# A change to a kernel

A Trainium2 kernel in raw Bass. Each change is traced through the code before it is run; then its result is given, and at the end why.

## The inputs

From the reference program:

~~~python
D_MODEL = 1024
BATCH = 1
SEQ = 256
DEPTH = 2
DEC_BATCH = 8
DEC_SEQ = 4
PAST_LEN = 2048
PAGE_SIZE = 128
CHUNK = 128
N_GROUPS_A = 8
D_A = 1024
GROUP_A = D_A // N_GROUPS_A
D_B = 1024
CONV_W = 3
D_PLE = 256
N_KEYS = 128
N_EXPERTS = N_KEYS * N_KEYS
PEER_HEADS = 8
D_QUERY = 256
D_HALF = D_QUERY // 2
TOPK = 16
PEER_BLOCK = 256
EPS = 1e-6
D_IN = 2 * D_A + 3 * D_B + 2 * D_MODEL
kernel_name = 'hybrid_gmlp_shortconv_peer_decoder_step'
_drawn_inputs = setup_inputs
def setup_inputs(seed: int = 0) -> dict:
    key = jax.random.key(seed)
    ks = jax.random.split(key, 32)
    f32 = jnp.float32
    nrm = lambda k, s, sc: (jax.random.normal(k, s, f32) * sc).astype(f32)
    gain = lambda k, s: 1.0 + 0.02 * jax.random.normal(k, s, f32)
    return {
        'x_prompt': nrm(ks[0], (BATCH, SEQ, D_MODEL), 1.0),
        'x_sample': nrm(ks[1], (DEC_BATCH, DEC_SEQ, D_MODEL), 1.0),
        'state_conv': nrm(ks[2], (DEPTH, DEC_BATCH, CONV_W - 1, D_B), 1.0),
        'p_prompt': nrm(ks[3], (DEPTH, BATCH, SEQ, D_PLE), 1.0),
        'p_sample': nrm(ks[4], (DEPTH, DEC_BATCH, DEC_SEQ, D_PLE), 1.0),
        'ln1': gain(ks[5], (DEPTH, D_MODEL)),
        'w_in': nrm(ks[6], (DEPTH, D_MODEL, D_IN), D_MODEL ** -0.5),
        'ln_v': gain(ks[7], (DEPTH, D_A)),
        'w_s': nrm(ks[8], (DEPTH, N_GROUPS_A, CHUNK, CHUNK), CHUNK ** -0.5),
        'b_s': gain(ks[9], (DEPTH, N_GROUPS_A, CHUNK)),
        'conv_w': nrm(ks[10], (DEPTH, CONV_W, D_B), CONV_W ** -0.5),
        'w_a': nrm(ks[11], (DEPTH, D_A, D_MODEL), D_A ** -0.5),
        'w_b': nrm(ks[12], (DEPTH, D_B, D_MODEL), D_B ** -0.5),
        'w_o': nrm(ks[13], (DEPTH, D_MODEL, D_MODEL), D_MODEL ** -0.5),
        'ln2': gain(ks[14], (DEPTH, D_MODEL)),
        'w_q': nrm(ks[15], (DEPTH, D_MODEL, PEER_HEADS * D_QUERY), D_MODEL ** -0.5),
        'k1': nrm(ks[16], (DEPTH, N_KEYS, D_HALF), D_HALF ** -0.5),
        'k2': nrm(ks[17], (DEPTH, N_KEYS, D_HALF), D_HALF ** -0.5),
        'u_tab': nrm(ks[18], (DEPTH, N_EXPERTS, D_MODEL), D_MODEL ** -0.5),
        'v_tab': nrm(ks[19], (DEPTH, N_EXPERTS, D_MODEL), PEER_HEADS ** -0.5),
        'ln3': gain(ks[20], (DEPTH, D_MODEL)),
        'w_pg': nrm(ks[21], (DEPTH, D_MODEL, D_MODEL), D_MODEL ** -0.5),
        'w_ple': nrm(ks[22], (DEPTH, D_PLE, D_MODEL), D_PLE ** -0.5),
        'ln_f': gain(ks[23], (D_MODEL,)),
    }
def setup_inputs(seed=0):
    import zlib
    import numpy as np
    out = dict(_drawn_inputs(seed))
    spreads = {}
    factors = {'ln3': 19.532, 'ln_f': 8.435}
    for name, (base, spread) in spreads.items():
        noise = np.random.default_rng([zlib.crc32(name.encode()), seed]).standard_normal(out[name].shape)
        drawn = base * np.exp(spread * noise) if base else spread * noise
        out[name] = __import__('jax').numpy.asarray(drawn.astype(out[name].dtype))
    for name, factor in factors.items():
        out[name] = (out[name] * factor).astype(out[name].dtype)
    return out
~~~

## The kernel

This version passes the check below. Parts that the changes do not touch are left out, as marked.

~~~python
import concourse.bass as bass
from concourse import mybir
from contextlib import ExitStack
P = 128
DEPTH = 2
D = 1024
C = D // P
SEQ, DEC_B, DEC_S = 256, 8, 4
DEC = DEC_B * DEC_S
T = SEQ + DEC
CHUNK = 128
GROUPS = 8
HEADS = 8
KEYS = 128
TOPK = 16
D_PLE = 256
CP = D_PLE // P
EPS = 1e-6
TT = 96
NT = T // TT
ROUTES = NT * HEADS
EXT = 2 + SEQ + DEC_B * (2 + DEC_S)
SEGS = ["v", "u", "c", "x", "b", "ga", "gb"]
Q_A = 14
Q_B = 16
Q_O = 18
Q_Q = 20
Q_U = 24
Q_V = Q_U + KEYS // 4
Q_PLE = Q_V + KEYS // 4
Q_PG = Q_PLE + 1
QUADS = Q_PG + 2
UNITS = 4 * QUADS
U_MIX = 12
GROUP = 4
N_GROUPS = T // GROUP
PER_QUAD = N_GROUPS // U_MIX
U_ONLY = 3
U_TOP = KEYS // 4 - U_ONLY - U_MIX
N_FINE = 4 * (U_TOP + U_ONLY)
E_MIX = 4 * (U_TOP + U_ONLY)
EVACS = UNITS - KEYS
NORMS = 4
SQUARES = 4 * C
LATE_FIRST = [4, 5, 6, 7, 0, 1, 2, 3]
PREPS = 8 * C + CP
T_OPS = 4 * C
X_UPS = 2 * C
F32 = mybir.dt.float32
F32R = mybir.dt.float32r
U32 = mybir.dt.uint32
ALU = mybir.AluOpType
ACT = mybir.ActivationFunctionType
AX = mybir.AxisListType
LOWEST = -3.0e38
def hybrid_trunk(nc, stream, x_in, pe_in, conv_in, gains_in, ws_in, ws_blk_in, bias_in, keys_in,
                 y_out, conv_out, v_out):
    ctx = ExitStack()
    with ctx:
        def sb(name, shape, dt, where=ctx):
            return where.enter_context(nc.sbuf_tensor(name, shape, dt))
        def sem(name):
            return ctx.enter_context(nc.semaphore(name))
# ... lines 64 to 69 left out
        iota = sb("iota", [P, P], F32)
        ident = sb("ident", [P, P], F32)
        ones = sb("ones", [P, P], F32)
        eps = sb("eps", [P, 1], F32)
        spare = sb("spare", [P, 1], F32)
        routeT = sb("routeT", [P, 3, T], F32)
        hot1 = sb("hot1", [P, 4, P], F32)
        hot2 = sb("hot2", [P, 4, P], F32)
        act_u = sb("act_u", [P, 2, T], F32)
# ... lines 79 to 92 left out
        after = sb("after", [P, C, 2 + 2 * DEC_B], F32, mixer)
        taps = sb("taps", [P, 3, C], F32, mixer)
        mixer.close()
        routing = ExitStack()
        scores = sb("scores", [TT, ROUTES, 2, KEYS], F32, routing)
        row = sb("row", [TT, 4, KEYS], F32, routing)
        best = sb("best", [TT, 4, TOPK], F32, routing)
        besti = sb("besti", [TT, 4, TOPK], U32, routing)
        bestf = sb("bestf", [TT, 4, TOPK], F32, routing)
        hit = sb("hit", [TT, 4, TOPK, TOPK], F32, routing)
        top = sb("top", [TT, 2, TOPK], F32, routing)
        pick = sb("pick", [TT, 2, TOPK], U32, routing)
        pick2 = sb("pick2", [TT, 4, TOPK], U32, routing)
        pickf = sb("pickf", [TT, 4, TOPK], F32, routing)
        route = sb("route", [TT, 3, ROUTES, TOPK], F32, routing)
        total = sb("total", [TT, ROUTES], F32, routing)
        routing.close()
        front.close()
        mat = sb("mat", [P, KEYS, T], F32)
        sq = ext[:, :, 0:T]
        keys = z[:, 5 * C, 0:2 * KEYS].rearrange("p (h k) -> p h k", h=2)
        cut = hit[:, 0:2, :, :].rearrange("p r (h a) b -> p (r h) (a b)", h=2)
        cand = hit[:, 2:4, :, :]
        cand2 = row[:, :, :].rearrange("p (r h) (a b) -> p r (h a) b", r=2, b=TOPK)
        ps = ctx.enter_context(nc.psum_tensor("ps", [P, 8, 512], F32))
        x_keep = nc.dram_tensor("x_keep", (P, C * T), F32, kind="Internal").ap()
        raw_in = [sem(f"raw_in{j}") for j in range(4)]
        hi = sem("hi")
        lo = sem("lo")
# ... lines 122 to 125 left out
        evac = sem("evac")
        passed = sem("passed")
# ... lines 128 to 157 left out
        sc_ok = sem("sc_ok")
        sc_in = sem("sc_in")
# ... lines 160 to 163 left out
        rT_in = sem("rT_in")
        hot_ok = sem("hot_ok")
        g_ok = sem("g_ok")
        g_used = sem("g_used")
        au_used = sem("au_used")
        m_hi = sem("m_hi")
        m_lo = sem("m_lo")
        block = ctx.enter_context(nc.Block())
        def flat(ap):
            return ap.rearrange("p a b -> p (a b)")
        def sample(ap):
            return ap.rearrange("p c (b s) -> p c b s", b=DEC_B)
        def unit_ap(tensor, k):
            return tensor[:, bass.ds(k, 1), :].rearrange("p o n -> p (o n)")
        @block.sync
        def _(sp):
# ... lines 180 to 183 left out
            for j in range(4):
                sp.dma_start(raw[:, j, :], quads[j, 0]).then_inc(raw_in[j], 16)
            with sp.Fori(1, DEPTH * QUADS) as q:
                free = [sp.snap(q * 4 + (j - 3)) for j in range(4)]
# ... lines 188 to 191 left out
            for j in range(2):
                sp.wait_ge(lo, DEPTH * UNITS + (j - 3))
                sp.dma_start(raw[:, j, :], quads[j, 0]).then_inc(raw_in[j], 16)
        @block.gpsimd
        def _(pool):
# ... lines 197 to 201 left out
            def sum_chunks(n, order=range(C)):
                acc = sq[:, order[0], :]
                for k in range(1, C):
                    pool.wait_ge(sq_ok, n + k + 1)
                    a = pool.tensor_tensor(acc, acc, sq[:, order[k], :], ALU.add)
                    if k < C - 1:
                        pool.drain()
                a.then_inc(sum_ok, 1)
            with pool.Fori(0, DEPTH) as L:
# ... lines 211 to 251 left out
                for k, at in enumerate((16, 24, 0)):
                    for c in range(C):
                        w = taps[:, k, c:c + 1]
                        pool.tensor_scalar(z[:, at + c, 0:SEQ], ext[:, c, k:k + SEQ], w, None, ALU.mult)
                        pool.tensor_scalar(z[:, at + c, SEQ:T].rearrange("p (b s) -> p b s", b=DEC_B),
                                           sample(ext[:, :, 2 + SEQ:EXT])[:, c, :, k:k + DEC_S], w, None, ALU.mult)
                pool.drain().then_inc(cx_ok, 1)
                pool.wait_ge(cx_ok, L + 1)
                pool.sem_inc(passed, 1)
                pool.dma_start(conv_out[bass.ds(L, 1)].rearrange("o p c s -> (o p) (c s)"),
                               flat(after[:, :, :])).then_inc(out_c, 16)
                pool.tensor_tensor(z[:, 16:24, :], z[:, 16:24, :], z[:, 24:32, :], ALU.add)
                pool.drain()
                pool.tensor_tensor(z[:, 16:24, :], z[:, 16:24, :], z[:, 0:8, :], ALU.add)
                pool.drain()
                pool.wait_ge(evac, L * EVACS + (4 + 4 * 10))
                pool.sem_inc(passed, 1)
                pool.tensor_tensor(z[:, 32:40, :], z[:, 32:40, :], z[:, 16:24, :], ALU.mult).then_inc(conv_ok, 1)
                pool.wait_ge(t_ok, L * T_OPS + 3 * C)
                pool.sem_inc(passed, 1)
                pool.dma_start(keys[:, :, :], keys_in[bass.ds(L, 1)].rearrange("o p h k -> (o p) h k")
                               ).then_inc(keys_got, 16)
                sum_chunks(L * SQUARES + 2 * C)
                pool.wait_ge(evac, L * EVACS + (4 + 4 * Q_Q))
                pool.sem_inc(passed, 1)
                pool.dma_start(x_keep, flat(x[:, :, :])).then_inc(kept, 16)
                pool.wait_ge(lo, L * UNITS + 4 * Q_U + 2)
                pool.sem_inc(passed, 1)
                pool.sem_inc(lo_half, 2)
                def lower(k, lo_col, hi_col):
                    return pool.tensor_tensor(w_lo[:, k % 2, lo_col:hi_col], raw[:, k, lo_col:hi_col],
                                              w_hi[:, k % 2, lo_col:hi_col].bitcast(F32), ALU.subtract)
                with pool.Fori(0, U_TOP + U_ONLY) as i:
                    for j in range(4):
                        pool.wait_ge(hi_half, L * N_FINE + i * 4 + (j + 1))
                        lower((j + 2) % 4, 0, D // 2).then_inc(lo_half, 1)
                        pool.wait_ge(hi, L * UNITS + i * 4 + (4 * Q_U + j + 3))
                        lower((j + 2) % 4, D // 2, D).then_inc(lo, 1)
                with pool.Fori(Q_V - U_MIX, Q_V) as q:
                    for j in range(4):
                        pool.wait_ge(hi, L * UNITS + q * 4 + (j + 3))
                        lower((j + 2) % 4, 0, D).then_inc(lo, 1)
                pool.wait_ge(au_used, L * (4 * U_MIX) + (4 * U_MIX + 2))
                pool.sem_inc(passed, 1)
                pool.dma_start(act_u[:, :, :], pe_in[bass.ds(L, 1)].rearrange("o p c t -> (o p) c t")
                               ).then_inc(pe_got, 16)
                pool.wait_ge(m_lo, L * KEYS + C)
                pool.sem_inc(passed, 1)
                pool.dma_start(flat(x[:, :, :]), x_keep).then_inc(back, 16)
                sum_chunks(L * SQUARES + 3 * C, LATE_FIRST)
            sum_chunks(DEPTH * SQUARES)
# ... lines 303 to 311 left out
        def _(act):
            for _ in range(4):
                act.nop().then_inc(evac, 1)
            act.wait_ge(const_dve, 3)
            def squares(c):
                act.activation(sq[:, c, :], x[:, c, :], ACT.Square).then_inc(sq_ok, 1)
            act.wait_ge(gains_got, 16)
            for c in range(C):
                act.wait_ge(x_got[c // 2], 16)
                act.activation(h_hi[:, c, :], x[:, c, :], ACT.Copy, scale=gains[:, 0, 0, c:c + 1]).then_inc(op_hi, 1)
            for j in range(2):
                act.wait_ge(raw_in[j], 16)
                act.activation(w_hi[:, j, :], raw[:, j, :], ACT.Copy).then_inc(hi, 1)
            for c in range(C):
                squares(c)
            with act.Fori(0, DEPTH) as L:
                q0 = act.snap(L * QUADS)
                u0 = act.snap(L * UNITS)
                def split(q, j):
                    act.wait_ge(raw_in[j], (q0 + q) * 16 + 16)
                    act.activation(w_hi[:, j % 2, :], raw[:, j, :], ACT.Copy).then_inc(hi, 1)
                def segment(q_first, quads, evacuate):
                    with act.Fori(0, quads) as i:
                        for j in range(4):
                            act.wait_ge(mm, u0 + i * 4 + (4 * q_first + j + 1))
                            evacuate(i, j).then_inc(evac, 1)
                            split(i + (q_first + (j + 2) // 4), (j + 2) % 4)
                def fine_segment(first, quads):
                    with act.Fori(first, first + quads) as i:
                        for j in range(4):
                            k = (j + 2) % 4
                            act.wait_ge(mm_half, L * N_FINE + i * 4 + (j + 1))
                            act.wait_ge(raw_in[k], (q0 + i) * 16 + (16 * (Q_U + (j + 2) // 4) + 16))
                            act.activation(w_hi[:, k % 2, 0:D // 2], raw[:, k, 0:D // 2], ACT.Copy
                                           ).then_inc(hi_half, 1)
                            act.wait_ge(mm, u0 + i * 4 + (4 * Q_U + j + 1))
                            act.activation(w_hi[:, k % 2, D // 2:D], raw[:, k, D // 2:D], ACT.Copy
                                           ).then_inc(hi, 1)
                            act.activation(unit_ap(mat, i * 4 + j), ps[:, j, 0:T], ACT.Gelu_apprx_tanh
                                           ).then_inc(evac, 1)
                def bring_table(func):
                    act.activation(spare[:, :], eps[:, :], func)
                def mean_root(n):
                    bring_table(ACT.Sqrt)
                    act.wait_ge(ss_ok, L * NORMS + n)
                    act.activation(root[:, :], ps[:, 4, 0:T], ACT.Sqrt, bias=eps[:, 0:1],
                                   scale=1.0 / D).then_inc(rt_ok, 1)
                def upper(dst, src, scale=1.0):
                    act.activation(dst, src, ACT.Copy, scale=scale).then_inc(op_hi, 1)
                def gain(kind, c):
                    return gains[:, :, :, :].rearrange("p l k c -> p (l k c)")[:, bass.ds(L * (8 * C) + kind * C + c, 1)]
                def emptied(n):
                    act.wait_ge(evac, L * EVACS + (n + 5))
                def to_z(first, func):
                    def evacuate(i, j):
                        return act.activation(unit_ap(z, i * 4 + (first + j)), ps[:, j, 0:T], func)
                    return evacuate
                def step(q, j):
                    act.wait_ge(mm, u0 + q * 4 + (j + 1))
                    split(q + (j + 2) // 4, (j + 2) % 4)
                def gelu(n):
                    emptied(n)
                    return act.activation(unit_ap(z, n), unit_ap(z, n), ACT.Gelu_apprx_tanh)
# ... lines 375 to 444 left out
                for g in range(ROUTES // 2):
                    act.wait_ge(sc_ok, L * (ROUTES // 2) + (g + 1))
                    act.activation(scores[:, 2 * g:2 * g + 2, :, :].rearrange("p a b k -> p (a b k)"),
                                   ps[0:TT, 4 + g % 4, :], ACT.Copy).then_inc(sc_in, 1)
                act.wait_ge(kept, L * 16 + 16)
                bring_table(ACT.Gelu_apprx_tanh)
                fine_segment(0, U_TOP)
                act.wait_ge(top_ok, L + 1)
                act.activation(route[:, 2, :, :], route[:, 2, :, :], ACT.Exp).then_inc(ex_ok, 1)
                bring_table(ACT.Gelu_apprx_tanh)
                fine_segment(U_TOP, U_ONLY)
                with act.Fori(0, U_MIX) as i:
                    for j in range(4):
                        step(i + (Q_U + U_TOP + U_ONLY), j)
                        act.wait_ge(au_used, L * (4 * U_MIX) + i * 4 + (j + 1))
                        act.activation(act_u[:, j % 2, :], ps[:, j, 0:T], ACT.Gelu_apprx_tanh).then_inc(evac, 1)
                def mat_upper(e, j):
                    act.activation(h_hi[:, j, :], unit_ap(mat, e), ACT.Copy).then_inc(m_hi, 1)
                act.wait_ge(g_used, L * N_GROUPS + (N_GROUPS + 2))
                for j in range(3):
                    mat_upper(j, j)
                act.wait_ge(au_used, L * (4 * U_MIX) + (4 * U_MIX + 2))
                act.sem_inc(passed, 1)
                with act.Fori(0, KEYS // 4 - 1) as i:
                    for j in range(4):
# ... lines 470 to 478 left out
                def gained(k):
                    act.wait_ge(x_up, L * X_UPS + (C + k + 1))
                    upper(b_hi[:, LATE_FIRST[k], :], x[:, LATE_FIRST[k], :], gain(3, LATE_FIRST[k]))
# ... lines 482 to 485 left out
                for j in range(4):
                    step(Q_PLE, j)
                    for c in (2 * j, 2 * j + 1):
                        a = act.activation(z[:, c, :], ps[:, 4 + c % 4, 0:T], ACT.Copy)
                    a.then_inc(evac, 1)
                    for k in (2 * j, 2 * j + 1):
                        if j < 2:
# ... lines 493 to 495 left out
                def sigmoid(c):
                    emptied(4 * (Q_PG - KEYS // 4) + c)
                    act.activation(z[:, 8 + c, :], z[:, 8 + c, :], ACT.Sigmoid).then_inc(sig, 1)
                def next_operand(c):
                    act.wait_ge(x_up, L * X_UPS + (2 * C + c + 1))
                    upper(h_hi[:, c, :], x[:, c, :], gain(7, c))
                    squares(c)
# ... lines 503 to 514 left out
            act.wait_ge(ss_ok, DEPTH * NORMS + 1)
            act.activation(root[:, :], ps[:, 4, 0:T], ACT.Sqrt, bias=eps[:, 0:1], scale=1.0 / D).then_inc(rt_ok, 1)
        @block.vector
        def _(dve):
            dve.memset(ones[:, :], 1.0).then_inc(const_dve, 1)
            dve.memset(ident[:, :], 1.0).then_inc(const_dve, 1)
            dve.memset(eps[:, :], EPS).then_inc(const_dve, 1)
            for _ in range(2):
                dve.nop().then_inc(au_used, 1)
                dve.nop().then_inc(g_used, 1)
            dve.wait_ge(gains_got, 16)
            dve.sem_inc(x_up, C)
# ... lines 527 to 531 left out
            for j in range(2):
                dve.wait_ge(hi, j + 1)
                dve.tensor_tensor(w_lo[:, j, :], raw[:, j, :], w_hi[:, j, :].bitcast(F32),
                                  ALU.subtract).then_inc(lo, 1)
            dve.wait_ge(const_pool, 2)
            with dve.Fori(0, DEPTH) as L:
                u0 = dve.snap(L * UNITS)
                def split(q, j):
                    dve.wait_ge(hi, u0 + q * 4 + (j + 1))
                    dve.tensor_tensor(w_lo[:, j % 2, :], raw[:, j, :], w_hi[:, j % 2, :].bitcast(F32),
                                      ALU.subtract).then_inc(lo, 1)
                def ahead(q, j):
                    split(q + (j + 2) // 4, (j + 2) % 4)
                def segment(q_first, quads):
                    dve.sem_inc(passed, 1)
                    with dve.Fori(0, quads) as i:
                        for j in range(4):
                            ahead(i + q_first, j)
                def gain(kind, c):
                    return gains[:, :, :, :].rearrange("p l k c -> p (l k c)")[:, bass.ds(L * (8 * C) + kind * C + c, 1)]
                def evacuated(quads):
                    dve.wait_ge(evac, L * EVACS + (4 + 4 * quads))
                def inverse_root(n):
                    dve.wait_ge(rt_ok, L * NORMS + n)
                    dve.reciprocal(root[:, :], root[:, :])
                    dve.drain()
                def normalised(kind, c, src):
                    dve.scalar_tensor_tensor(out=unit_ap(t_op, c), in0=unit_ap(src, c), scalar=gain(kind, c),
                                             in1=root[:, :], op0=ALU.mult, op1=ALU.mult).then_inc(t_ok, 1)
                def lower(n, c, hi_of, lo_of, src):
                    dve.wait_ge(op_hi, L * PREPS + n + 1)
                    dve.tensor_tensor(unit_ap(lo_of, c), unit_ap(src, c), unit_ap(hi_of, c).bitcast(F32),
                                      ALU.subtract).then_inc(op_lo, 1)
                def lower_scaled(n, c, kind, hi_of, lo_of):
                    dve.wait_ge(op_hi, L * PREPS + n + 1)
                    dve.scalar_tensor_tensor(out=lo_of[:, c, :], in0=x[:, c, :], scalar=gain(kind, c),
                                             in1=hi_of[:, c, :].bitcast(F32), op0=ALU.mult, op1=ALU.subtract
                                             ).then_inc(op_lo, 1)
                def evacuate(q, j, dst, factor):
                    dve.wait_ge(mm, u0 + q * 4 + (j + 1))
                    dve.tensor_tensor(dst, ps[:, j, 0:T], factor, ALU.mult).then_inc(evac, 1)
# ... lines 573 to 623 left out
                for c in range(C):
                    dve.wait_ge(mm, u0 + (4 * Q_O + c + 1))
                    dve.tensor_tensor(x[:, c, :], x[:, c, :], ps[:, c % 4, 0:T], ALU.add).then_inc(evac, 1)
                    ahead(Q_O + c // 4, c % 4)
                    lower_scaled(5 * C + c, c, 2, b_hi, b_lo)
# ... lines 629 to 642 left out
                for j in range(4):
                    evacuate(Q_Q + 3, j, z[:, 12 + j, :], root[:, :])
                    ahead(Q_Q + 3, j)
                def top16(pairs):
                    for dst, idx, src, spare in pairs:
                        dve.max(dst[:, 0:8], src)
                    dve.drain()
                    for dst, idx, src, spare in pairs:
                        dve.match_replace(spare, dst[:, 0:8], src, LOWEST)
                        dve.max_index(idx[:, 0:8], dst[:, 0:8], src)
                    dve.drain()
                    for dst, idx, src, spare in pairs:
                        dve.max(dst[:, 8:16], spare)
                    dve.drain()
                    for dst, idx, src, spare in pairs:
                        dve.max_index(idx[:, 8:16], dst[:, 8:16], spare)
                    dve.drain()
                def choose(pair):
                    grid = [TT, 2, TOPK, TOPK]
                    dve.tensor_copy(row[:, :, :].rearrange("p h k -> p (h k)"),
                                    scores[:, bass.ds(pair * 2, 2), :, :].rearrange("p r h k -> p (r h k)"))
                    dve.drain()
                    top16([(best[:, h, :], besti[:, h, :], row[:, h, :], cut[:, h, :]) for h in range(4)])
                    dve.tensor_copy(bestf[:, :, :], besti[:, :, :])
                    by_route = best[:, :, :].rearrange("p (r h) k -> p r h k", h=2)
                    dve.tensor_tensor(cand[:, :, :, :], by_route[:, :, 0, :].unsqueeze(3).to_broadcast(grid),
                                      by_route[:, :, 1, :].unsqueeze(2).to_broadcast(grid), ALU.add)
                    dve.drain()
                    top16([(top[:, r, :], pick[:, r, :], flat(cand[:, r, :, :]), flat(cand2[:, r, :, :]))
                           for r in range(2)])
                    ranks = pick2[:, :, :].rearrange("p (r h) k -> p r h k", h=2)
                    dve.tensor_scalar(ranks[:, :, 0, :], pick[:, :, :], 4, None, ALU.logical_shift_right)
                    dve.tensor_scalar(ranks[:, :, 1, :], pick[:, :, :], 15, None, ALU.bitwise_and)
                    dve.drain()
                    dve.tensor_copy(pickf[:, :, :], pick2[:, :, :])
                    for r in range(2):
                        dve.tensor_scalar(route[:, 2, bass.ds(pair * 2 + r, 1), :].rearrange("p o k -> p (o k)"),
                                          top[:, r, :], top[:, r, 0:1], None, ALU.subtract)
                    dve.drain()
                    grid = [TT, 4, TOPK, TOPK]
                    dve.tensor_tensor(hit[:, :, :, :], pickf[:, :, :].unsqueeze(3).to_broadcast(grid),
                                      iota[0:TT, 0:TOPK].unsqueeze(1).unsqueeze(1).to_broadcast(grid),
                                      ALU.is_equal)
                    dve.drain()
                    dve.tensor_tensor(hit[:, :, :, :], hit[:, :, :, :],
                                      bestf[:, :, :].unsqueeze(2).to_broadcast(grid), ALU.mult)
                    dve.drain()
                    for r in range(2):
                        dve.tensor_reduce(route[:, 0:2, bass.ds(pair * 2 + r, 1), :].rearrange(
                            "p h o k -> p h (o k)"), hit[:, 2 * r:2 * r + 2, :, :], AX.X, ALU.add)
                dve.wait_ge(sc_in, L * (ROUTES // 2) + ROUTES // 2)
                dve.sem_inc(passed, 1)
                with dve.Fori(0, ROUTES // 2) as pair:
                    choose(pair)
                dve.drain().then_inc(top_ok, 1)
                before = KEYS - -(-4 * (3 * TOPK + 1) * ROUTES // (4 * T)) - 1
                dve.memset(mat[:, E_MIX:before, :], 1.0)
                dve.wait_ge(ex_ok, L + 1)
                dve.tensor_reduce(total[:, :], route[:, 2, :, :], AX.X, ALU.add)
                dve.drain()
                dve.reciprocal(total[:, :], total[:, :])
                dve.drain()
                dve.tensor_tensor(route[:, 2, :, :], route[:, 2, :, :],
                                  total[:, :].unsqueeze(2).to_broadcast([TT, ROUTES, TOPK]), ALU.mult)
                dve.drain().then_inc(rt_w, 1)
                dve.wait_ge(rT_ok, L + 1)
                for k in range(3):
                    dve.tensor_copy(routeT[:, k, :], ps[:, 4 + k, 0:T])
                dve.drain().then_inc(rT_in, 1)
                def one_hots(g, half):
                    k = 2 * half
                    grid = [P, 2, P]
                    dve.tensor_tensor(hot2[:, k:k + 2, :], iota[:, :].unsqueeze(1).to_broadcast(grid),
                                      routeT[:, 1, bass.ds(g * GROUP + k, 2)].unsqueeze(2).to_broadcast(grid),
                                      ALU.is_equal)
                    for t in (k, k + 1):
                        h = dve.tensor_scalar(hot1[:, t, :], iota[:, :], routeT[:, 0, bass.ds(g * GROUP + t, 1)],
                                              routeT[:, 2, bass.ds(g * GROUP + t, 1)], ALU.is_equal, ALU.mult)
                    h.then_inc(hot_ok, 1)
                def spread(i, last=False):
                    tile_after = {1: 0, 3: 1, 4: 2, 5: 3}
                    tiles = 0
                    for k in range(PER_QUAD):
                        g = i * PER_QUAD + k
                        for half in range(2):
                            dve.wait_ge(g_ok, 2 * (L * N_GROUPS + g) + (half + 1))
                            if not (last and k == PER_QUAD - 1):
                                one_hots(g + 1, half)
                        dve.wait_ge(au_used, L * (4 * U_MIX) + i * 4 + (tiles + 2))
                        part = mat[:, :, bass.ds(g * GROUP, GROUP)]
                        dve.tensor_tensor(part, part, ps[:, 4 + k % 2, :].rearrange("p (k e) -> p e k", k=GROUP),
                                          ALU.mult).then_inc(g_used, 1)
                        if k in tile_after:
                            j = tile_after[k]
                            dve.wait_ge(evac, L * EVACS + i * 4 + (4 * (Q_U + U_TOP + U_ONLY) + 5 + j))
                            dve.wait_ge(g_used, L * N_GROUPS + g + 3)
                            tile = unit_ap(mat, i * 4 + (E_MIX + j))
                            dve.tensor_tensor(tile, tile, act_u[:, j % 2, :], ALU.mult).then_inc(au_used, 1)
                            tiles += 1
                dve.memset(mat[:, before:KEYS, :], 1.0)
                evacuated(Q_U + U_TOP + U_ONLY)
                one_hots(0, 0)
                one_hots(0, 1)
# ... lines 746 to 749 left out
                def mat_lower(e, j):
                    dve.wait_ge(m_hi, L * KEYS + e + 1)
                    dve.tensor_tensor(h_lo[:, j, :], unit_ap(mat, e), h_hi[:, j, :].bitcast(F32),
                                      ALU.subtract).then_inc(m_lo, 1)
                for j in range(3):
                    mat_lower(j, j)
                dve.wait_ge(lo, u0 + 4 * Q_V + 2)
                dve.sem_inc(passed, 1)
                with dve.Fori(0, KEYS // 4 - 1) as i:
# ... lines 759 to 761 left out
                for c in range(CP):
                    dve.wait_ge(op_hi, L * PREPS + (7 * C + c + 1))
                    dve.tensor_tensor(h_lo[:, 4 + c, :], act_u[:, c, :], h_hi[:, 4 + c, :].bitcast(F32),
                                      ALU.subtract).then_inc(op_lo, 1)
                for j in range(3):
                    ahead(Q_PLE - 1, j)
# ... lines 768 to 772 left out
                for k, c in enumerate(LATE_FIRST):
                    if k == 4:
                        ahead(Q_PLE - 1, 3)
                    dve.tensor_tensor(x[:, c, :], x[:, c, :], ps[:, c, 0:T], ALU.add).then_inc(x_up, 1)
                for j in range(4):
                    for k in (2 * j, 2 * j + 1):
                        lower_scaled(7 * C + CP + k, LATE_FIRST[k], 3, b_hi, b_lo)
                    ahead(Q_PLE, j)
                def gate(c):
                    dve.wait_ge(sig, L * C + (c + 1))
                    dve.tensor_tensor(z[:, 8 + c, :], z[:, 8 + c, :], z[:, c, :], ALU.mult).then_inc(plus, 1)
                def add_gated(c):
                    dve.wait_ge(plus, L * C + (c + 1))
                    dve.tensor_tensor(x[:, c, :], x[:, c, :], z[:, 8 + c, :], ALU.add).then_inc(x_up, 1)
                def next_lower(c):
                    lower_scaled(8 * C + CP + c, c, 7, h_hi, h_lo)
# ... lines 789 to 816 left out
            def sum_squares(n, acc=0):
                pe.wait_ge(sum_ok, n)
                pe.matmul(ps[:, 4, 0:T], ones[:, :], sq[:, acc, :], start=True, stop=True).then_inc(ss_ok, 1)
# ... lines 820 to 822 left out
                def product(out, j, col, rhs_hi, rhs_lo, first, last):
                    wh = w_hi[:, j % 2, col:col + P]
                    wl = w_lo[:, j % 2, col:col + P]
                    pe.matmul(out, wh, rhs_hi, start=first, stop=False)
                    pe.matmul(out, wh, rhs_lo, start=False, stop=False)
                    return pe.matmul(out, wl, rhs_hi, start=False, stop=last)
                def unit(q, j, evac_q, a_hi, a_lo):
                    pe.wait_ge(lo, u0 + q * 4 + (j + 1))
                    pe.wait_ge(evac, e0 + evac_q * 4 + (j + 1))
                    for c in range(C):
                        m = product(ps[:, j, 0:T], j, c * P, a_hi[:, c, :], a_lo[:, c, :], c == 0, c == C - 1)
                    m.then_inc(mm, 1)
                def segment(q_first, quads, a_hi=h_hi, a_lo=h_lo, skipped=0):
                    pe.sem_inc(passed, 1)
                    with pe.Fori(0, quads) as i:
                        for j in range(4):
                            unit(i + q_first, j, i + (q_first - skipped), a_hi, a_lo)
                def operand(n):
                    pe.wait_ge(op_lo, L * PREPS + n)
                def first_quad(q, n, skipped=0, a_hi=h_hi, a_lo=h_lo, squares=None,
                               order=range(C)):
                    for j in range(4):
                        pe.wait_ge(lo, u0 + (q * 4 + j + 1))
                        pe.wait_ge(evac, e0 + ((q - skipped) * 4 + j + 1))
                        for k, c in enumerate(order):
                            if j == 0:
                                operand(n + k + 1)
                            m = product(ps[:, j, 0:T], j, c * P, a_hi[:, c, :], a_lo[:, c, :], k == 0, k == C - 1)
                        m.then_inc(mm, 1)
                        if j == 1 and squares is not None:
                            sum_squares(L * NORMS + squares, order[0])
# ... lines 854 to 902 left out
                def fine_segment(first, quads):
                    pe.sem_inc(passed, 1)
                    with pe.Fori(first, first + quads) as i:
                        for j in range(4):
                            pe.wait_ge(evac, e0 + i * 4 + (4 * Q_U + j + 1))
                            for c in range(C):
                                if c == 0:
                                    pe.wait_ge(lo_half, L * (N_FINE + 2) + i * 4 + (j + 1))
                                if c == C // 2:
                                    m.then_inc(mm_half, 1)
                                    pe.wait_ge(lo, u0 + i * 4 + (4 * Q_U + j + 1))
                                m = product(ps[:, j, 0:T], j, c * P, h_hi[:, c, :], h_lo[:, c, :],
                                            c == 0, c == C - 1)
                            m.then_inc(mm, 1)
# ... lines 917 to 946 left out
                def expert_unit(q, j, e, first=False, last=False):
                    pe.wait_ge(lo, u0 + q * 4 + (j + 1))
                    pe.wait_ge(m_lo, L * KEYS + e + 1)
                    for c in range(C):
                        m = product(ps[:, c, 0:T], j, c * P, h_hi[:, j, :], h_lo[:, j, :], first, last)
                    m.then_inc(mm, 1)
# ... lines 953 to 975 left out
def kernel(x_prompt, x_sample, state_conv, p_prompt, p_sample, ln1, w_in, ln_v, w_s, b_s, conv_w, w_a, w_b,
# ... lines 977 to 980 left out
    def lay(a):
        return np.ascontiguousarray(np.asarray(a))
    def tiles(w):
        w = np.asarray(w)
        k, n = w.shape
        return w.reshape(k // P, P, n // P, P).transpose(2, 1, 0, 3).reshape(n // P, P, k)
    at = {n: i * 1024 for i, n in enumerate(["u", "v", "b", "c", "x", "ga", "gb"])}
# ... lines 988 to 1006 left out
    def tokens(prompt, sample):
        f = prompt.shape[-1]
        a = np.concatenate([np.asarray(prompt).reshape(SEQ, f), np.asarray(sample).reshape(DEC, f)])
        return lay(a.T.reshape(f // P, P, T).transpose(1, 0, 2))
    def per_feature(a):
        return np.asarray(a).reshape(C, P).T
# ... lines 1013 to 1034 left out
    ins = [nc.dram_tensor(n, a.shape, F32, kind="ExternalInput").ap() for n, a in arrays.items()]
    shapes = {"y_out": (P, C, T), "conv_out": (DEPTH, P, C, 2 + 2 * DEC_B),
              "v_out": (DEPTH, P, C, DEC)}
    outs = [nc.dram_tensor(n, sh, F32, kind="ExternalOutput").ap() for n, sh in shapes.items()]
# ... lines 1039 to 1041 left out
    after = got["conv_out"]
# ... lines 1043 to 1047 left out
~~~

## The check

Each version is built for the chip and then run in the instruction-level simulator with its race detector on. The run must end, and the outputs must be finite and agree with the reference within bounds. A version can fail by a data race, a semaphore race, a deadlock, NaN or inf, wrong values, a read of memory that it has not written, or a refusal by the build. The simulator fills memory that was never written with NaN and refuses most reads of bytes that still belong to an earlier tile. The race detector takes semaphore waits and drains, with what follows from them, as order. Queue order serves between TensorE's matmuls and transposes, except in the row-tile case below; on another engine it does not order a compute instruction's write after an earlier compute instruction's read, whatever the distance. It also counts as data races, when nothing orders them, two engines on one PSUM bank and 32-partition quadrant, reads included; two matmuls from different row tiles of one tiling mode into one bank and quadrant; and two Pool instructions in which different Q7 cores both read or both write the same 16 partitions, the cores being counted from each operand's start partition. A wait on an engine's compute instruction covers its earlier compute instructions. Most reads of SBUF or PSUM bytes last written under another tensor's name are refused, padding included.

## Change 1, to the kernel above

~~~diff
--- before.py
+++ after.py
@@ -35,7 +35,7 @@
 GROUP = 4
 N_GROUPS = T // GROUP
 PER_QUAD = N_GROUPS // U_MIX
-U_ONLY = 3
+U_ONLY = 4
 U_TOP = KEYS // 4 - U_ONLY - U_MIX
 N_FINE = 4 * (U_TOP + U_ONLY)
 E_MIX = 4 * (U_TOP + U_ONLY)
@@ -98,12 +98,8 @@
         row = sb("row", [TT, 4, KEYS], F32, routing)
         best = sb("best", [TT, 4, TOPK], F32, routing)
         besti = sb("besti", [TT, 4, TOPK], U32, routing)
-        bestf = sb("bestf", [TT, 4, TOPK], F32, routing)
         hit = sb("hit", [TT, 4, TOPK, TOPK], F32, routing)
-        top = sb("top", [TT, 2, TOPK], F32, routing)
         pick = sb("pick", [TT, 2, TOPK], U32, routing)
-        pick2 = sb("pick2", [TT, 4, TOPK], U32, routing)
-        pickf = sb("pickf", [TT, 4, TOPK], F32, routing)
         route = sb("route", [TT, 3, ROUTES, TOPK], F32, routing)
         total = sb("total", [TT, ROUTES], F32, routing)
         routing.close()
@@ -115,6 +111,14 @@
         cand = hit[:, 2:4, :, :]
         cand2 = row[:, :, :].rearrange("p (r h) (a b) -> p r (h a) b", r=2, b=TOPK)
         ps = ctx.enter_context(nc.psum_tensor("ps", [P, 8, 512], F32))
+        iota_ps = ps[:, 7, 0:P]
+        def small(at, n):
+            return ps[0:TT, 6, at:at + n]
+        bestf = small(0, 64).rearrange("p (h k) -> p h k", h=4)
+        best2 = small(64, 64).rearrange("p (h k) -> p h k", h=4)
+        pick2 = small(128, 64).bitcast(U32).rearrange("p (h k) -> p h k", h=4)
+        pickf = small(192, 64).rearrange("p (h k) -> p h k", h=4)
+        inverse = small(256, ROUTES)
         x_keep = nc.dram_tensor("x_keep", (P, C * T), F32, kind="Internal").ap()
         raw_in = [sem(f"raw_in{j}") for j in range(4)]
         hi = sem("hi")
@@ -165,7 +169,9 @@
         hot_ok = sem("hot_ok")
         g_ok = sem("g_ok")
         g_used = sem("g_used")
-        au_used = sem("au_used")
+        iota_ok = sem("iota_ok")
+        au_ok = sem("au_ok")
+        ones_ok = sem("ones_ok")
         m_hi = sem("m_hi")
         m_lo = sem("m_lo")
         block = ctx.enter_context(nc.Block())
@@ -291,7 +297,7 @@
                     for j in range(4):
                         pool.wait_ge(hi, L * UNITS + q * 4 + (j + 3))
                         lower((j + 2) % 4, 0, D).then_inc(lo, 1)
-                pool.wait_ge(au_used, L * (4 * U_MIX) + (4 * U_MIX + 2))
+                pool.wait_ge(evac, L * EVACS + (4 + 4 * Q_V))
                 pool.sem_inc(passed, 1)
                 pool.dma_start(act_u[:, :, :], pe_in[bass.ds(L, 1)].rearrange("o p c t -> (o p) c t")
                                ).then_inc(pe_got, 16)
@@ -336,7 +342,7 @@
                             act.wait_ge(mm, u0 + i * 4 + (4 * q_first + j + 1))
                             evacuate(i, j).then_inc(evac, 1)
                             split(i + (q_first + (j + 2) // 4), (j + 2) % 4)
-                def fine_segment(first, quads):
+                def fine_segment(first, quads, beside=None):
                     with act.Fori(first, first + quads) as i:
                         for j in range(4):
                             k = (j + 2) % 4
@@ -349,6 +355,8 @@
                                            ).then_inc(hi, 1)
                             act.activation(unit_ap(mat, i * 4 + j), ps[:, j, 0:T], ACT.Gelu_apprx_tanh
                                            ).then_inc(evac, 1)
+                            if beside is not None:
+                                beside(i * 4 + j)
                 def bring_table(func):
                     act.activation(spare[:, :], eps[:, :], func)
                 def mean_root(n):
@@ -446,24 +454,35 @@
                     act.wait_ge(sc_ok, L * (ROUTES // 2) + (g + 1))
                     act.activation(scores[:, 2 * g:2 * g + 2, :, :].rearrange("p a b k -> p (a b k)"),
                                    ps[0:TT, 4 + g % 4, :], ACT.Copy).then_inc(sc_in, 1)
+                act.drain()
+                act.activation(iota_ps, iota[:, :], ACT.Copy).then_inc(iota_ok, 1)
                 act.wait_ge(kept, L * 16 + 16)
                 bring_table(ACT.Gelu_apprx_tanh)
                 fine_segment(0, U_TOP)
                 act.wait_ge(top_ok, L + 1)
                 act.activation(route[:, 2, :, :], route[:, 2, :, :], ACT.Exp).then_inc(ex_ok, 1)
                 bring_table(ACT.Gelu_apprx_tanh)
-                fine_segment(U_TOP, U_ONLY)
+                def one_tiles(e, n):
+                    return act.activation(mat[:, bass.ds(e, n), :].rearrange("p o t -> p (o t)"),
+                                          ones[:, 0:1].to_broadcast([P, n * T]), ACT.Copy)
+                per_unit = (KEYS - E_MIX) // (4 * U_ONLY)
+                fine_segment(U_TOP, U_ONLY - 1,
+                             lambda u: one_tiles((u - 4 * U_TOP) * per_unit + E_MIX, per_unit))
+                act.wait_ge(rT_in, L + 1)
+                act.sem_inc(passed, 1)
+                fine_segment(U_TOP + U_ONLY - 1, 1,
+                             lambda u: one_tiles((u - 4 * U_TOP) * per_unit + E_MIX, per_unit))
+                act.drain().then_inc(ones_ok, 1)
                 with act.Fori(0, U_MIX) as i:
                     for j in range(4):
                         step(i + (Q_U + U_TOP + U_ONLY), j)
-                        act.wait_ge(au_used, L * (4 * U_MIX) + i * 4 + (j + 1))
-                        act.activation(act_u[:, j % 2, :], ps[:, j, 0:T], ACT.Gelu_apprx_tanh).then_inc(evac, 1)
+                        act.activation(ps[:, j, 0:T], ps[:, j, 0:T], ACT.Gelu_apprx_tanh).then_inc(au_ok, 1)
                 def mat_upper(e, j):
                     act.activation(h_hi[:, j, :], unit_ap(mat, e), ACT.Copy).then_inc(m_hi, 1)
                 act.wait_ge(g_used, L * N_GROUPS + (N_GROUPS + 2))
                 for j in range(3):
                     mat_upper(j, j)
-                act.wait_ge(au_used, L * (4 * U_MIX) + (4 * U_MIX + 2))
+                act.wait_ge(evac, L * EVACS + (4 + 4 * Q_V))
                 act.sem_inc(passed, 1)
                 with act.Fori(0, KEYS // 4 - 1) as i:
                     for j in range(4):
@@ -520,7 +539,6 @@
             dve.memset(ident[:, :], 1.0).then_inc(const_dve, 1)
             dve.memset(eps[:, :], EPS).then_inc(const_dve, 1)
             for _ in range(2):
-                dve.nop().then_inc(au_used, 1)
                 dve.nop().then_inc(g_used, 1)
             dve.wait_ge(gains_got, 16)
             dve.sem_inc(x_up, C)
@@ -659,25 +677,24 @@
                     dve.drain()
                 def choose(pair):
                     grid = [TT, 2, TOPK, TOPK]
-                    dve.tensor_copy(row[:, :, :].rearrange("p h k -> p (h k)"),
-                                    scores[:, bass.ds(pair * 2, 2), :, :].rearrange("p r h k -> p (r h k)"))
+                    r0 = 2 * pair
+                    top16([(best[:, h, :], besti[:, h, :], scores[:, r0 + h // 2, h % 2, :], cut[:, h, :])
+                           for h in range(4)])
+                    dve.tensor_copy(best2[:, :, :], best[:, :, :])
+                    dve.tensor_copy(bestf[:, :, :], besti[:, :, :])
                     dve.drain()
-                    top16([(best[:, h, :], besti[:, h, :], row[:, h, :], cut[:, h, :]) for h in range(4)])
-                    dve.tensor_copy(bestf[:, :, :], besti[:, :, :])
-                    by_route = best[:, :, :].rearrange("p (r h) k -> p r h k", h=2)
-                    dve.tensor_tensor(cand[:, :, :, :], by_route[:, :, 0, :].unsqueeze(3).to_broadcast(grid),
-                                      by_route[:, :, 1, :].unsqueeze(2).to_broadcast(grid), ALU.add)
+                    firsts = best[:, :, :].rearrange("p (r h) k -> p r h k", h=2)
+                    seconds = best2[:, :, :].rearrange("p (r h) k -> p r h k", h=2)
+                    dve.tensor_tensor(cand[:, :, :, :], firsts[:, :, 0, :].unsqueeze(3).to_broadcast(grid),
+                                      seconds[:, :, 1, :].unsqueeze(2).to_broadcast(grid), ALU.add)
                     dve.drain()
-                    top16([(top[:, r, :], pick[:, r, :], flat(cand[:, r, :, :]), flat(cand2[:, r, :, :]))
-                           for r in range(2)])
+                    top16([(route[:, 2, r0 + r, :], pick[:, r, :], flat(cand[:, r, :, :]),
+                            flat(cand2[:, r, :, :])) for r in range(2)])
                     ranks = pick2[:, :, :].rearrange("p (r h) k -> p r h k", h=2)
                     dve.tensor_scalar(ranks[:, :, 0, :], pick[:, :, :], 4, None, ALU.logical_shift_right)
                     dve.tensor_scalar(ranks[:, :, 1, :], pick[:, :, :], 15, None, ALU.bitwise_and)
                     dve.drain()
                     dve.tensor_copy(pickf[:, :, :], pick2[:, :, :])
-                    for r in range(2):
-                        dve.tensor_scalar(route[:, 2, bass.ds(pair * 2 + r, 1), :].rearrange("p o k -> p (o k)"),
-                                          top[:, r, :], top[:, r, 0:1], None, ALU.subtract)
                     dve.drain()
                     grid = [TT, 4, TOPK, TOPK]
                     dve.tensor_tensor(hit[:, :, :, :], pickf[:, :, :].unsqueeze(3).to_broadcast(grid),
@@ -688,22 +705,25 @@
                                       bestf[:, :, :].unsqueeze(2).to_broadcast(grid), ALU.mult)
                     dve.drain()
                     for r in range(2):
-                        dve.tensor_reduce(route[:, 0:2, bass.ds(pair * 2 + r, 1), :].rearrange(
-                            "p h o k -> p h (o k)"), hit[:, 2 * r:2 * r + 2, :, :], AX.X, ALU.add)
+                        dve.tensor_reduce(route[:, 0:2, r0 + r, :], hit[:, 2 * r:2 * r + 2, :, :], AX.X, ALU.add)
                 dve.wait_ge(sc_in, L * (ROUTES // 2) + ROUTES // 2)
                 dve.sem_inc(passed, 1)
-                with dve.Fori(0, ROUTES // 2) as pair:
+                for pair in range(ROUTES // 2):
                     choose(pair)
+                dve.drain()
+                of_all = [TT, ROUTES, TOPK]
+                dve.tensor_copy(inverse, route[:, 2, :, 0])
+                dve.drain()
+                dve.tensor_tensor(route[:, 2, :, :], route[:, 2, :, :], inverse.unsqueeze(2).to_broadcast(of_all),
+                                  ALU.subtract)
                 dve.drain().then_inc(top_ok, 1)
-                before = KEYS - -(-4 * (3 * TOPK + 1) * ROUTES // (4 * T)) - 1
-                dve.memset(mat[:, E_MIX:before, :], 1.0)
                 dve.wait_ge(ex_ok, L + 1)
                 dve.tensor_reduce(total[:, :], route[:, 2, :, :], AX.X, ALU.add)
                 dve.drain()
-                dve.reciprocal(total[:, :], total[:, :])
+                dve.reciprocal(inverse, total[:, :])
                 dve.drain()
-                dve.tensor_tensor(route[:, 2, :, :], route[:, 2, :, :],
-                                  total[:, :].unsqueeze(2).to_broadcast([TT, ROUTES, TOPK]), ALU.mult)
+                dve.tensor_tensor(route[:, 2, :, :], route[:, 2, :, :], inverse.unsqueeze(2).to_broadcast(of_all),
+                                  ALU.mult)
                 dve.drain().then_inc(rt_w, 1)
                 dve.wait_ge(rT_ok, L + 1)
                 for k in range(3):
@@ -712,11 +732,11 @@
                 def one_hots(g, half):
                     k = 2 * half
                     grid = [P, 2, P]
-                    dve.tensor_tensor(hot2[:, k:k + 2, :], iota[:, :].unsqueeze(1).to_broadcast(grid),
+                    dve.tensor_tensor(hot2[:, k:k + 2, :], iota_ps.unsqueeze(1).to_broadcast(grid),
                                       routeT[:, 1, bass.ds(g * GROUP + k, 2)].unsqueeze(2).to_broadcast(grid),
                                       ALU.is_equal)
                     for t in (k, k + 1):
-                        h = dve.tensor_scalar(hot1[:, t, :], iota[:, :], routeT[:, 0, bass.ds(g * GROUP + t, 1)],
+                        h = dve.tensor_scalar(hot1[:, t, :], iota_ps, routeT[:, 0, bass.ds(g * GROUP + t, 1)],
                                               routeT[:, 2, bass.ds(g * GROUP + t, 1)], ALU.is_equal, ALU.mult)
                     h.then_inc(hot_ok, 1)
                 def spread(i, last=False):
@@ -728,18 +748,21 @@
                             dve.wait_ge(g_ok, 2 * (L * N_GROUPS + g) + (half + 1))
                             if not (last and k == PER_QUAD - 1):
                                 one_hots(g + 1, half)
-                        dve.wait_ge(au_used, L * (4 * U_MIX) + i * 4 + (tiles + 2))
+                        dve.wait_ge(evac, L * EVACS + i * 4 + (4 * (Q_U + U_TOP + U_ONLY) + 4 + tiles))
                         part = mat[:, :, bass.ds(g * GROUP, GROUP)]
                         dve.tensor_tensor(part, part, ps[:, 4 + k % 2, :].rearrange("p (k e) -> p e k", k=GROUP),
                                           ALU.mult).then_inc(g_used, 1)
                         if k in tile_after:
                             j = tile_after[k]
-                            dve.wait_ge(evac, L * EVACS + i * 4 + (4 * (Q_U + U_TOP + U_ONLY) + 5 + j))
+                            dve.wait_ge(au_ok, L * (4 * U_MIX) + i * 4 + (j + 1))
                             dve.wait_ge(g_used, L * N_GROUPS + g + 3)
                             tile = unit_ap(mat, i * 4 + (E_MIX + j))
-                            dve.tensor_tensor(tile, tile, act_u[:, j % 2, :], ALU.mult).then_inc(au_used, 1)
+                            dve.tensor_tensor(tile, tile, ps[:, j, 0:T], ALU.mult).then_inc(evac, 1)
                             tiles += 1
-                dve.memset(mat[:, before:KEYS, :], 1.0)
+                dve.wait_ge(iota_ok, L + 1)
+                dve.sem_inc(passed, 1)
+                dve.wait_ge(ones_ok, L + 1)
+                dve.sem_inc(passed, 1)
                 evacuated(Q_U + U_TOP + U_ONLY)
                 one_hots(0, 0)
                 one_hots(0, 1)
~~~

### Trace

**Step 1. Hunks in order.**
- Constants: `U_ONLY` 3 to 4, so `U_TOP` goes 17 to 16.
- SBUF: `bestf`, `top`, `pick2`, `pickf` leave.
- PSUM views appear: `iota_ps` in bank 7; `bestf`, `best2`, `pick2`, `pickf`, `inverse` in bank 6.
- Semaphores: `au_used` goes; `iota_ok`, `au_ok`, `ones_ok` come.
- Pool: the `act_u` load waits on `evac`.
- ACT: `fine_segment` gains `beside`; a drain and the iota copy are added; `one_tiles` fills `mat` with ones; a wait on `rT_in` is added; the mix GELU runs in place in `ps[:, j]`.
- DVE: `choose` reads `scores` directly and writes the best values to `route[:, 2]`; one subtraction covers all routes; the memsets go; `one_hots` reads `iota_ps`; `spread` reads `ps[:, j]` and increments `evac`.

**Step 2. Counts.** T = 288, ROUTES = 24. `U_TOP + U_ONLY` stays 20, so `N_FINE` = 80 and `E_MIX` = 80 are unchanged. `per_unit` = 48/16 = 3. Unit 64 fills tiles 80..82, unit 75 fills 113..115, unit 79 fills 125..127. Coverage is exact and in bounds.

**Step 3. Does `one_tiles` overwrite live routing data?** `mat` is allocated after `routing.close()`, so they may share bytes. The first three quads (tiles 80..115) come after `act.wait_ge(top_ok, L + 1)`. By then the DVE drain has finished with `scores`, `row`, `best` and `hit`; only `route` and `total` stay live. The old `before` is 128 - 5 - 1 = 122, placing these in tile 122 or later, byte 140544 on. Removing 256 + 128 + 256 + 256 = 896 bytes moves `route` down to 139648 or later. Tile 115 ends at 133632. The last quad, tiles 116..127, follows `act.wait_ge(rT_in, L + 1)`, after the transposes and copies. The exact addresses are left out, but the old bound leaves 6016 bytes.

**Step 4. Can the wait on `rT_in` deadlock?** DVE reaches `rT_in` through `ex_ok`, which ACT gives earlier, then `rt_w` and `rT_ok` from PE. PE's calls of `fine_segment` and its transposes lie in the lines left out (917 to 946). If the transposes came after the last fine quad, PE would lack `lo_half` for its third unit. PE's helper takes `first`, which permits a split, but the printed lines do not show where it falls. No deadlock follows from what is printed; this stays a risk.

**Step 5. `choose`, hazards inside DVE.** `top16` first writes `best` from `scores`, then drains. The previous pair's closing `tensor_reduce` reads `hit` without a drain after it; the next write to `hit` is `match_replace` into `cut`, after that first drain. `best2` and `bestf` are written after a drain and drained before use. `cand2` in `row` was last read before several drains. `pick2`, `pickf` and `hit` each have drains between producer and consumer. Across pairs, the first `max` overwrites `best`, whose readers were drained after `cand`. No write after read is left open.

**Step 6. Operand rules.** The Trainium skill's PSUM page allows a VectorE instruction one PSUM tensor input. The `cand` add has `firsts` in SBUF and `seconds` in PSUM. The comparison has `pickf` in PSUM and `iota` in SBUF; the multiply has `hit` and `bestf`; the route operations have `route` and `inverse`; `spread` has `mat` and `ps`; `hot2` has `iota_ps` and `routeT`. Each has one. All PSUM writes are 4-byte, `pick2` included. Pool touches none.

**Step 7. Values.** `inverse` first holds `route[:, 2, :, 0]`, each route's largest value, copied after a drain and drained before the in-place subtraction. So the scalar is not read while being changed. The reciprocal overwrites `inverse` after two drains, and the product is drained before `rt_w`. The softmax arithmetic is the same.

**Step 8. Bank 6.** ACT reads bank 6 at g = 2, 6, 10. DVE writes it after `sc_in` reaches 12 for the layer. PE's output into bank 6, as the `routeT` copies show, is for the transposes, after the drained `rt_w`. DVE's last use of `inverse` precedes that drain. Banks 0..3 serve the fine units meanwhile, so these accesses do not meet.

**Step 9. Bank 7.** The last score group, g = 11, is in bank 7. `act.drain()` stands between its read and the iota write. Is `iota` itself ordered for ACT? DVE waits `const_pool` 2 before its layer loop, later `lo` increments feed PE, and ACT waits on `mm` and `sc_ok`. DVE waits `iota_ok` before `one_hots`. Group products use banks 4 and 5. Expert units write bank 7 only after `m_lo`, which follows `one_hots` on DVE.

**Step 10. Mix tiles in PSUM.** ACT waits `mm`, transforms bank j and increments `au_ok`. DVE for i = 0, j = 0 waits `au_ok` at 1; at i = 6, j = 2 it waits 27; at i = 11, j = 3 it waits 48. Layer 1 adds 48. DVE then reads bank j and increments `evac`; PE's next mix quad waits for that before rewriting the bank. PE, ACT and DVE are thus chained on each bank.

**Step 11. Two incrementers of `evac`.** DVE's first mix increment follows `evacuated(Q_U + U_TOP + U_ONLY)`, so all ACT fine increments are in. ACT's next ones follow its wait for `4 + 4 * Q_V`, which needs all 48 DVE increments. The two groups never mix. DVE's own wait with `4 + tiles` asks for exactly the tiles it multiplied: at i = 0, tiles = 0 it is the fine total, at i = 11, tiles = 3 it adds 47. It keeps the read-modify-write of `part` behind the previous tile.

**Step 12. Does later evacuation stall the mix?** PE's unit (i+1, 0) needs tile (i, 0), done at k = 1 once group 6i + 1 exists. Tile (i, 3) needs group 6i + 5. If PE issues each quad's groups with that quad, these precede the next quad's reuse. That interleaving is left out; nothing printed forms a cycle.

**Step 13. Ones and removed waits.** `one_tiles` reads `ones`, covered by `const_dve` 3. The ACT drain increments `ones_ok`, and DVE waits for it before the first `part`. Pool's former wait on `au_used` and ACT's after the first `mat_upper` calls become the full `evac` count, reached only after the final tile multiply. `act_u` no longer has a mix reader, so the Pool load is safe; `mat_upper` of tiles from 80 on also follows that wait.

**Step 14. Weighing.** No race, illegal operand or wrong count appears. The riskiest new access is the ones fill over old routing bytes, closed by `top_ok` and `act.wait_ge(rT_in, L + 1)`. The remaining doubt is PE's hidden order around the transposes, which could only produce a hang. A pass is forecast.

Verdict before the run: it passes the check (chance of passing: 77 in 100).

### Result

The version passed the check. It also gave the right result on a Trainium2 chip.

## Why change 1 passed

A near version failed with a data race:

~~~text
RaceCondition: Single-core race (core 0)
WRITE(ps) without proper synchronization with prior op READ(ps) which is Activation instruction #259, but this WRITE is only synchronized with Activation instructions through #255.
Prior Instruction I-1844 : ACT Activation wait:S[sc_ok]>=R[Activation_tmp_1841] out=[dt.float32@scores_set+5632:[[6144, 96], [1, 512]]] in=[dt.float32@ps_set+3584:[[4096, 96], [1, 512]], 0, 1, 0] func=ActivationFunctionType.Copy  update:S[sc_in]++1
Current Instruction I-1845 : ACT Activation out=[dt.float32@ps_set+3584:[[4096, 128], [1, 128]]] in=[dt.float32@iota_set:[[128, 128], [1, 128]], 0, 1, 0] func=ActivationFunctionType.Copy  update:S[iota_ok]++1
~~~

From that version to this one:

~~~diff
--- before.py
+++ after.py
@@ -455,4 +455,5 @@
                     act.activation(scores[:, 2 * g:2 * g + 2, :, :].rearrange("p a b k -> p (a b k)"),
                                    ps[0:TT, 4 + g % 4, :], ACT.Copy).then_inc(sc_in, 1)
+                act.drain()
                 act.activation(iota_ps, iota[:, :], ACT.Copy).then_inc(iota_ok, 1)
                 act.wait_ge(kept, L * 16 + 16)
@@ -741,4 +742,5 @@
                 def spread(i, last=False):
                     tile_after = {1: 0, 3: 1, 4: 2, 5: 3}
+                    tiles = 0
                     for k in range(PER_QUAD):
                         g = i * PER_QUAD + k
@@ -747,4 +749,5 @@
                             if not (last and k == PER_QUAD - 1):
                                 one_hots(g + 1, half)
+                        dve.wait_ge(evac, L * EVACS + i * 4 + (4 * (Q_U + U_TOP + U_ONLY) + 4 + tiles))
                         part = mat[:, :, bass.ds(g * GROUP, GROUP)]
                         dve.tensor_tensor(part, part, ps[:, 4 + k % 2, :].rearrange("p (k e) -> p e k", k=GROUP),
@@ -756,4 +759,5 @@
                             tile = unit_ap(mat, i * 4 + (E_MIX + j))
                             dve.tensor_tensor(tile, tile, ps[:, j, 0:T], ALU.mult).then_inc(evac, 1)
+                            tiles += 1
                 dve.wait_ge(iota_ok, L + 1)
                 dve.sem_inc(passed, 1)
~~~

The place most likely to break is PSUM bank 7 on ACT. The last score copy, g = 11, reads `ps[0:TT, 4 + g % 4, :]`, which is bank 7. The next engine instruction writes `iota_ps`, which is `ps[:, 7, 0:P]`.

The near version lacked `act.drain()` between them. Its message names this pair: I-1844 reads `ps_set+3584` (7 × 512) and updates `sc_in`; I-1845 writes the same offset and updates `iota_ok`. The detector found the write synchronised only through Activation #255, while the read is #259. The task's statement of the check gives the deciding rule: on an engine other than TensorE, queue order does not order a compute instruction's write after an earlier compute instruction's read. The printed drain supplies that order.

The other new sharing also holds. ACT's in-place GELU increments `au_ok`, DVE waits for it, multiplies from `ps[:, j, 0:T]` and increments `evac`, and PE waits for `evac` before refilling the bank. The ones fill stays off live `route` bytes: tiles 80 to 115 follow `top_ok` and, by the old bound, end at byte 133632, below `route` at 139648 or later, and tiles 116 to 127 follow `act.wait_ge(rT_in, L + 1)`. The final drain increments `ones_ok`, which DVE awaits before its first `part`. The near version also lacked the `evac` wait with `4 + tiles` in `spread`, which orders each `part` after the previous tile multiply. The near message says nothing about that wait or about these two chains.

The trace in hindsight. The forecast was right. Step 9 decided it: it placed g = 11 in bank 7 and named `act.drain()` between that read and the iota write, the very pair in the near message. Recounting gives 122 for the old `before`, 896 bytes removed, 6016 bytes to spare, and `au_ok` targets of 27 and 48. The pass settles the doubt in steps 4 and 12: PE's order around the transposes and the mix groups does not hang. Steps 3, 4, 8 and 12 rested partly on left-out lines; step 14 ranked the ones fill above the bank 7 reuse.

To carry over. When a change parks a constant over PSUM bytes that the same ScalarE queue has just read, check for a drain or a completion wait between the last read and the new write; adjacent issue is not enough for the race detector.
